# A change to a kernel

A Trainium2 kernel in raw Bass. Each change is traced through the code before it is run; then its result is given, and at the end why.

## The inputs

From the reference program:

~~~python
D_MODEL = 1024
BATCH = 1
SEQ = 512
DEPTH = 1
DEC_BATCH = 1
DEC_SEQ = 64
PAST_LEN = 512
CHUNK = 64
HEAD_DIM = 64
SWA_HEADS = 8
SWA_KV_HEADS = 2
SWA_GROUP = SWA_HEADS // SWA_KV_HEADS
WINDOW = 128
WINDOW_CHUNKS = WINDOW // CHUNK
SB_HEADS = 8
SB_BLOCK = 128
N_BUCKETS = 32
MAX_DISTANCE = 128
D_FF = 4 * D_MODEL
EPS = 1e-6
NEG_INF = -1e30
SWA_Q = SWA_HEADS * HEAD_DIM
SWA_KV = SWA_KV_HEADS * HEAD_DIM
SB_W = SB_HEADS * HEAD_DIM
D_IN = SWA_Q + 2 * SWA_KV + 3 * SB_W + 2 * D_MODEL
SPLITS = (SWA_Q, SWA_Q + SWA_KV, SWA_Q + 2 * SWA_KV, SWA_Q + 2 * SWA_KV + SB_W,
          SWA_Q + 2 * SWA_KV + 2 * SB_W, SWA_Q + 2 * SWA_KV + 3 * SB_W)
kernel_name = "streaming_swa_sink_stickbreak_hybrid_step"
_drawn_inputs = setup_inputs
def setup_inputs(seed: int = 0) -> dict:
    key = jax.random.key(seed)
    ks = jax.random.split(key, 20)
    f = jnp.float32
    def nrm(k, shape, scale):
        return jax.random.normal(k, shape, f) * scale
    swa_cache = min(WINDOW, PAST_LEN)
    return {
        "x_prompt": nrm(ks[0], (BATCH, SEQ, D_MODEL), 1.0),
        "x_sample": nrm(ks[1], (DEC_BATCH, DEC_SEQ, D_MODEL), 1.0),
        "cache_swa_k": nrm(ks[2], (DEPTH, DEC_BATCH, swa_cache, SWA_KV_HEADS, HEAD_DIM), 1.0),
        "cache_swa_v": nrm(ks[3], (DEPTH, DEC_BATCH, swa_cache, SWA_KV_HEADS, HEAD_DIM), 1.0),
        "cache_sb_k": nrm(ks[4], (DEPTH, DEC_BATCH, PAST_LEN, SB_HEADS, HEAD_DIM), 1.0),
        "cache_sb_v": nrm(ks[5], (DEPTH, DEC_BATCH, PAST_LEN, SB_HEADS, HEAD_DIM), 1.0),
        "rel_bias_table": nrm(ks[6], (N_BUCKETS, SWA_HEADS), 0.1),
        "g_norm1": 1.0 + nrm(ks[7], (DEPTH, D_MODEL), 0.05),
        "w_in": nrm(ks[8], (DEPTH, D_MODEL, D_IN), D_MODEL ** -0.5),
        "swa_sinks": nrm(ks[9], (DEPTH, SWA_HEADS), 0.5),
        "w_proj_a": nrm(ks[10], (DEPTH, SWA_Q, D_MODEL), SWA_Q ** -0.5),
        "w_proj_b": nrm(ks[11], (DEPTH, SB_W, D_MODEL), SB_W ** -0.5),
        "w_out": nrm(ks[12], (DEPTH, D_MODEL, D_MODEL), D_MODEL ** -0.5),
        "g_norm2": 1.0 + nrm(ks[13], (DEPTH, D_MODEL), 0.05),
        "w_up": nrm(ks[14], (DEPTH, D_MODEL, D_FF), D_MODEL ** -0.5),
        "w_down": nrm(ks[15], (DEPTH, D_FF, D_MODEL), D_FF ** -0.5),
        "g_final": 1.0 + nrm(ks[16], (D_MODEL,), 0.05),
    }
def setup_inputs(seed=0):
    import zlib
    import numpy as np
    out = dict(_drawn_inputs(seed))
    spreads = {}
    factors = {'cache_sb_k': 2.857, 'rel_bias_table': 8.0, 'swa_sinks': 8.0}
    for name, (base, spread) in spreads.items():
        noise = np.random.default_rng([zlib.crc32(name.encode()), seed]).standard_normal(out[name].shape)
        drawn = base * np.exp(spread * noise) if base else spread * noise
        out[name] = __import__('jax').numpy.asarray(drawn.astype(out[name].dtype))
    for name, factor in factors.items():
        out[name] = (out[name] * factor).astype(out[name].dtype)
    return out
~~~

## The kernel

This version passes the check below. Parts that the changes do not touch are left out, as marked.

~~~python
from contextlib import ExitStack
import numpy as np
import concourse.bass as bass
from concourse import mybir
F32 = mybir.dt.float32
F32R = mybir.dt.float32r
BF16 = mybir.dt.bfloat16
I32 = mybir.dt.int32
ALU = mybir.AluOpType
ACT = mybir.ActivationFunctionType
P = 128
D = 1024
KT = D // P
SEQ, NEW = 512, 64
TOK = SEQ + NEW
HALF = TOK // 2
TT = SEQ // P
PAST, WIN, CH = 512, 128, 64
HD, SBH, SWH, KVH = 64, 8, 8, 2
# ... lines 20 to 24 left out
QKV = 18
QA, KA, VA, QB, KB, VB = 0, 4, 5, 6, 10, 14
# ... lines 27 to 29 left out
SBW = 1408
# ... lines 31 to 33 left out
def build(nc, x_prompt, x_sample, cache_swa_k, cache_swa_v, cache_sb_k, cache_sb_v, rel_table, g1, w_in, sinks,
          w_pa, w_pb, w_out, g2, w_up, w_down, gf, consts, onehot, y_prompt, y_sample, p_swa_k, p_swa_v,
          p_sb_k, p_sb_v, s_swa_k, s_swa_v, s_sb_k, s_sb_v):
    with ExitStack() as ctx:
        def sem(name):
            return ctx.enter_context(nc.semaphore(name))
        base = -(-nc.sbuf_base // 64) * 64
        def at(name, shape, dt, off):
            return nc.alloc_sbuf_tensor_at(name, shape, dt, offset=base + off)
        top = [0]
        def keep(name, shape, dt=F32):
            size = int(np.prod(shape[1:])) * (2 if dt == BF16 else 4)
            t = at(name, shape, dt, top[0])
# ... lines 47 to 53 left out
        xoff = top[0]
# ... lines 55 to 74 left out
        wk = top[0]
        def work(name, shape, off, dt=F32):
            return at(name, shape, dt, wk + off)
        qkvT = work("qkvT", [P, QKV, TOK], 0)
        sp_hi = work("sp_hi", [P, SBW], 32256, F32R)
        sp_lo = work("sp_lo", [P, SBW], 37888, F32R)
        oa_hi = work("oa_hi", [P, 4, TOK], 43520, F32R)
        oa_lo = work("oa_lo", [P, 4, TOK], 43520 + 9216, F32R)
        gate = work("gate", [P, KT, TOK], 43520)
        m_a = work("m_a", [P, KT, TOK], 61952)
        ob_hi = work("ob_hi", [P, 4, TOK], 80384, F32R)
# ... lines 86 to 94 stand in the diff
        kR = work("kR", [P, TT + 1, 512], 80384)
        ckR = work("ckR", [P, 4, 512], 90624)
        bias = work("bias", [P, SWH, 2 * P], 61952)
        s_sw = work("s_sw", [P, 2, 2, 2 * P], 70144)
        pT = work("pT", [P, 2, 4, P], 74240)
        ka_st = work("ka_st", [HD, KVH, KEYS], 80384)
        vaR = work("vaR", [P, 6, P], 86016)
        kaR = work("kaR", [P, 2, P], 93440)
        ckaR = work("ckaR", [P, P], 94464)
        frow = work("frow", [SWH, RELS], 94976)
        oneh = work("oneh", [NB, RELS], 97024)
# ... lines 106 to 121 left out
        pan = ctx.enter_context(nc.psum_tensor("pan", [P, 2, 2, 512], F32))
        att = ctx.enter_context(nc.psum_tensor("att", [P, 4, 512], F32))
        x_spill = nc.dram_tensor("x_spill", [P, KT, TOK], F32, kind="Internal").ap()
        toep = nc.dram_tensor("toep", [SWH, P, RELS], F32, kind="Internal").ap()
        raw_in = [sem("raw_in0"), sem("raw_in1")]
        w_hi_ready, w_lo_ready = sem("w_hi_ready"), sem("w_lo_ready")
        tile_out = sem("tile_out")
        tile_taken = sem("tile_taken")
        x_in, xs_in = [sem("x_in0"), sem("x_in1")], sem("xs_in")
        ident_in, grow_in, const_in = sem("ident_in"), sem("grow_in"), sem("const_in")
        consts_ready = sem("consts_ready")
        gcol_out, gcol_ready = sem("gcol_out"), sem("gcol_ready")
        xT_out, xT_ready, h_hi_ready, h_ready = sem("xT_out"), sem("xT_ready"), sem("h_hi_ready"), sem("h_ready")
        ss_ready, ss_out, mean_ready, root_ready, rtok_ready = sem("ss_ready"), sem("ss_out"), sem("mean_ready"), sem("root_ready"), sem("rtok_ready")
        rrep_ready, rms_out, rms_ready = sem("rrep_ready"), sem("rms_out"), sem("rms_ready")
        spilled = sem("spilled")
        frow_out, frow_ready, toep_out, bias_in = sem("frow_out"), sem("frow_ready"), sem("toep_out"), sem("bias_in")
        ca_in = sem("ca_in")
        va_out, va_rows = sem("va_out"), sem("va_rows")
        sw_staged, sc_out, max_ready = sem("sw_staged"), sem("sc_out"), sem("max_ready")
        negm_ready, snk_ready, exp_ready, den_ready, rden_ready = sem("negm_ready"), sem("snk_ready"), sem("exp_ready"), sem("den_ready"), sem("rden_ready")
        p_ready, pT_out, pT_ready, swo_out, swo_hi, swo_taken = sem("p_ready"), sem("pT_out"), sem("pT_ready"), sem("swo_out"), sem("swo_hi"), sem("swo_taken")
        rows_out, vrows_ready, krows_ready = sem("rows_out"), sem("vrows_ready"), sem("krows_ready")
# ... lines 145 to 151 stand in the diff
        sq_ready, sq_added, h2_hi_ready, h2_ready = sem("sq_ready"), sem("sq_added"), sem("h2_hi_ready"), sem("h2_ready")
        uf_ready, u_hi_ready, u_ready = sem("uf_ready"), sem("u_hi_ready"), sem("u_ready")
        xo_out, xo_ready, gf_in, y_ready_v, y_ready_a = sem("xo_out"), sem("xo_ready"), sem("gf_in"), sem("y_ready_v"), sem("y_ready_a")
        zero_ready, newton = sem("zero_ready"), sem("newton")
        stored = sem("stored")
        def sw_cols(t):
            return slice(0, WIN + NEW) if t == TT else slice(P, 2 * P) if t == 0 else slice(0, 2 * P)
        def proj_tile(n):
            return 4 * (n // 4) + 2 * (n % 2) + (n // 2) % 2
        def halves(ap):
            return ap.rearrange("p (h t) -> p h t", h=2)
# ... lines 163 to 166 left out
        def first_panel(b):
            return b * 4 + 2
        def slot4(j):
            return (j + 2) % 4
        BANK = {"A": 0, "B": 512, "C": 1024}
        PROMPT_W = {"A": 512, "B": 512, "C": 384}
        SAMPLE_W = {"A": 512, "B": 512, "C": 256}
        PROMPT_KB = {0: (0, 0, 0, 512), 1: (2, 1024, 128, 384), 2: (1, 512, 256, 256), 3: (1, 768, 256, 256)}
        SAMPLE_KB = {0: (0, 0), 1: (0, 256), 2: (1, 512), 3: (1, 768), 4: (2, 1024)}
        PROMPT_ORDER, SAMPLE_ORDER = "BCA", "CBA"
# ... lines 177 to 179 left out
        def _(sp_):
            def load(slot, d, view, free):
                if free is not None:
                    sp_.wait_ge(w_lo_ready, free)
                for h in range(2):
                    sp_.dma_start(raw[:, slot, 4 * h:4 * h + 4, :], view(h)).then_inc(raw_in[slot], 16)
            def wide(w, c):
                v = w.rearrange("(k p) n -> p k n", p=P)
                return lambda h: v[:, 4 * h:4 * h + 4, bass.ts(c, 256)]
# ... lines 189 to 191 left out
            for part in range(2):
                cols = slice(part * D // 2, (part + 1) * D // 2)
# ... lines 194 to 205 left out
            sp_.dma_start(bias[:], bass.AP(toep.tensor, P - 1, [[RELS - 1, P], [P * RELS, SWH], [1, 2 * P]])).then_inc(bias_in, 16)
# ... lines 207 to 215 left out
            for rows, prompt, sample in ((kaR[:, 0, :], p_swa_k, None), (vaR[:, TT - 1, :], p_swa_v, None)):
                sp_.dma_start(prompt, rows).then_inc(stored, 16)
# ... lines 218 to 229 left out
            for rows, prompt, sample in ((kR, p_sb_k, s_sb_k), (vR, p_sb_v, s_sb_v)):
                sp_.dma_start(prompt.rearrange("(t p) n -> p t n", p=P), rows[:, 0:TT, :]).then_inc(stored, 16)
                sp_.dma_start(sample, rows[0:NEW, TT, :]).then_inc(stored, 16)
            with sp_.Fori(0, 3) as i:
# ... lines 234 to 239 left out
            sp_.wait_ge(sbo_taken, 10)
# ... lines 241 to 245 left out
            with sp_.Fori(0, 4) as c:
                for d in range(4):
                    load(1 - d % 2, None, (lambda h, c=c, d=d: w_up.rearrange("(k p) n -> p k n", p=P)
                                           [:, 4 * h:4 * h + 4, bass.ts(c * 4 + d, 256)]), c * 16 + 48 + 2 * d)
                for d in range(4):
                    load(1 - d % 2, None, (lambda h, c=c, d=d: w_down.rearrange("(c k p) n -> c p k n", p=P, k=KT)
                                           [bass.ds(c, 1), :, 4 * h:4 * h + 4, d * 256:(d + 1) * 256]
                                           .rearrange("c p k n -> (c p) k n")), c * 16 + 56 + 2 * d)
            for t in range(TT):
                sp_.wait_ge((y_ready_v, y_ready_a)[t % 2], t // 2 + 1)
                sp_.dma_start(y_prompt[t * P:(t + 1) * P, :], x_out[:, t, :]).then_inc(stored, 16)
            sp_.wait_ge(y_ready_v, 3)
            sp_.dma_start(y_sample, x_out[0:NEW, TT, :]).then_inc(stored, 16)
            sp_.wait_ge(stored, (6 + 4 + TT + 1) * 16)
        @block.gpsimd
        def _(pool):
            def split(slot, rs, j, ready):
                pool.wait_ge(w_hi_ready, ready)
                nc.gpsimd.tensor_tensor(w_lo[:, slot, :, :], raw[:, rs, :, j * P:(j + 1) * P],
# ... lines 265 to 279 stand in the diff
        @block.scalar
        def _(act):
            def round_w(panel, j, loads):
                act.wait_ge(raw_in[1 - j // 2], loads * 32)
                act.wait_ge(tile_out, 2 * panel - 6)
                nc.scalar.activation(w_hi[:, slot4(j), :, :], raw[:, 1 - j // 2, :, (j % 2) * P:(j % 2 + 1) * P],
                                     ACT.Copy).then_inc(w_hi_ready, 1)
            def round_at(n):
                act.wait_ge(raw_in[n // 2 % 2], (n // 4 + 1) * 32)
                act.wait_ge(tile_out, 2 * n - 6)
                nc.scalar.activation(w_hi[:, n % 4, :, :], raw[:, n // 2 % 2, :, (n % 2) * P:(n % 2 + 1) * P], ACT.Copy).then_inc(w_hi_ready, 1)
            def round_next(b, j):
                round_w(first_panel(b) + 4 + j, j, b + 2 + (j // 2))
# ... lines 293 to 311 left out
            for k in range(KT):
                act.wait_ge(xT_ready, k + 1)
                nc.scalar.activation(a_hi[:, k, :], xT[:, k, :], ACT.Copy, scale=gcol[:, k:k + 1]).then_inc(h_hi_ready, 1)
                if k in (1, 3, 5, 7):
                    squares(k // 2, (TT, 0, 1, 2)[k // 2])
                if k in (4, 6):
                    act.wait_ge(raw_in[0], 32)
                    nc.scalar.activation(w_hi[:, k // 2 - 2, :, :], raw[:, 0, :, (k // 2 - 2) * P:(k // 2 - 1) * P], ACT.Copy).then_inc(w_hi_ready, 1)
# ... lines 320 to 324 left out
            nc.scalar.activation(frow[:], pan[0:SWH, 1, 0, 0:RELS], ACT.Copy).then_inc(frow_ready, 1)
            act.wait_ge(raw_in[1], 32)
            for j in range(2):
                nc.scalar.activation(w_hi[:, 2 + j, :, :], raw[:, 1, :, j * P:(j + 1) * P], ACT.Copy).then_inc(w_hi_ready, 1)
            for n in range(4, 11):
                round_at(n)
            for i in range(2):
                for q in range(2):
                    def g(n):
                        return i * 10 + (5 * q + n)
                    def exps(n):
# ... lines 336 to 338 left out
                        for e in range(2):
                            nc.scalar.activation(s_sw[0:w, r, e, ks], s_sw[0:w, r, e, ks], ACT.Exp, bias=negm[0:w, r, e:e + 1],
                                                 accum_out=den[0:w, r, e:e + 1])
                        nc.scalar.activation(snk[0:w, r, :], snk[0:w, r, :], ACT.Exp).then_inc(exp_ready, 1)
                    def take_pT(n):
                        t, r = SW_ORDER[n], (5 * q + n) % 2
                        act.wait_ge(pT_out, g(n) + 1)
                        if t == TT:
                            for kb, kn in ((0, P), (1, NEW)):
                                last = nc.scalar.activation(pT[0:kn, r, 2 * kb:2 * kb + 2, 0:NEW],
                                                            att[0:kn, 2, kb * 256:kb * 256 + 256].rearrange("p (e n) -> p e n", e=2)[:, :, 0:NEW], ACT.Copy)
                        else:
                            lo = 256 if t == 0 else 0
                            last = nc.scalar.activation(pT[:, r, lo // P:, :].rearrange("p a n -> p (a n)"), att[:, 2, lo:], ACT.Copy)
# ... lines 353 to 368 left out
            for j in range(4):
                act.wait_ge(ckT_out, j + 1)
                nc.scalar.activation(cKT[:, j, :], att[:, 2 + j % 2, :], ACT.Copy).then_inc(ckT_ready, 1)
            round_at(21)
            for t in range(TT + 1):
                n = width(t)
                act.wait_ge(rows_out, TT + 2 + t)
                nc.scalar.activation(vR[0:n, t, :], att[0:n, t % 2, :], ACT.Copy).then_inc(vrows_ready, 1)
            def sb_logs(u, order, wid):
                for n, bank in enumerate(order):
                    cs = slice(BANK[bank], BANK[bank] + wid[bank])
                    act.wait_ge(nabs_ready, u * 3 + n + 1)
                    nc.scalar.activation(sp[:, cs], sp[:, cs], ACT.Exp).then_inc(e_ready, 1)
                    if n:
                        ln(u, n - 1, order, wid)
                ln(u, 2, order, wid)
            def ln(u, n, order, wid):
                cs = slice(BANK[order[n]], BANK[order[n]] + wid[order[n]])
                act.wait_ge(e_ready, u * 3 + n + 1)
                nc.scalar.activation(sp[:, cs], sp[:, cs], ACT.Ln, bias=1.0).then_inc(l_ready, 1)
            def sb_weights(u, order, wid):
                for n, bank in enumerate(order):
# ... lines 391 to 411 stand in the diff
                    round_next(i + 5, 2 * q)
                    if q == 0 and with_gates:
# ... lines 414 to 425 stand in the diff
                nc.scalar.activation(a_hi[:, proj_tile(n), :], mg[:, n % 2, 1, :], ACT.Copy).then_inc(m_hi_ready, 1)
                if n % 2:
                    round_next(9, n // 2)
            for n in range(KT):
                act.wait_ge(tile_taken, 2 * (first_panel(10) + n) + 2)
                nc.scalar.activation(h_hi[:, n, :], xT[:, n, :], ACT.Copy, scale=gcol[:, KT + n:KT + n + 1]).then_inc(h2_hi_ready, 1)
                act.wait_ge(sq_added, n + 1)
                nc.scalar.activation(sq[:, n % 2, :], xT[:, n, :], ACT.Square).then_inc(sq_ready, 1)
                round_next(10 + n // 4, n % 4)
            def root(n):
                act.wait_ge(mean_ready, n)
                nc.scalar.activation(rtok[:, 0:TT + 1], ss[:, 0:TT + 1], ACT.Sqrt).then_inc(root_ready, 1)
            def up_body(c, i, norm=False):
                for j in range(4):
# ... lines 440 to 443 left out
                    nc.scalar.activation(a_hi[:, i * 4 + j, :], up_f[:, j % 2, :], ACT.Copy).then_inc(u_hi_ready, 1)
# ... lines 445 to 447 left out
            with act.Fori(0, 3) as c:
                with act.Fori(0, 2) as i:
                    for j in range(4):
                        round_next(c * 4 + i + 14, j)
                with act.Fori(0, 2) as i:
                    up_body(c + 1, i)
            act.preload_act_table(ACT.Sqrt)
            for n in range(KT):
                if n < 4:
                    round_next(26, n)
                act.wait_ge(tile_taken, 2 * (first_panel(26) + n) + 2)
# ... lines 459 to 463 left out
            for t in (1, 3):
                nc.scalar.activation(x_out[:, t, :], x_out[:, t, :], ACT.Copy, scale=rtok[:, t:t + 1]).then_inc(y_ready_a, 1)
        @block.vector
        def _(dve):
# ... lines 468 to 484 left out
            def h_low(k):
                dve.wait_ge(h_hi_ready, k + 1)
                dve.wait_ge(xT_ready, k + 1)
                nc.vector.scalar_tensor_tensor(out=a_lo[:, k, :], in0=xT[:, k, :], scalar=gcol[:, k:k + 1],
                                               in1=a_hi[:, k, :].bitcast(F32), op0=ALU.mult, op1=ALU.subtract).then_inc(h_ready, 1)
# ... lines 490 to 496 left out
            def token_rms(n, spread=True):
# ... lines 498 to 506 left out
                nc.vector.scalar_tensor_tensor(out=rtok[:, cols], in0=corr[:, cols], scalar=1.5, in1=rtok[:, cols],
                                               op0=ALU.add, op1=ALU.mult).then_inc(rtok_ready, 1)
# ... lines 509 to 516 left out
            nc.vector.tensor_scalar(ss[:, 0:TT + 1], ss[:, 0:TT + 1], 1.0 / D, EPS, ALU.mult, ALU.add).then_inc(mean_ready, 1)
# ... lines 518 to 551 left out
            for i in range(2):
                for q in range(2):
                    def g(n):
                        return i * 10 + (5 * q + n)
                    def scores(n):
# ... lines 557 to 570 left out
                        nc.vector.tensor_tensor(snk[0:w, r, :], negm[0:w, r, :], ns, ALU.subtract).then_inc(snk_ready, 1)
                    def norm(n):
# ... lines 573 to 575 left out
                        nc.vector.tensor_tensor(den[0:w, r, :], den[0:w, r, :], snk[0:w, r, :], ALU.add).then_inc(den_ready, 1)
# ... lines 577 to 582 left out
                    def outputs(n):
# ... lines 584 to 589 left out
                        for e in range(2):
                            cols = oa_hi[e * HD:(e + 1) * HD, i * 2 + q, c0:c0 + w]
                            last = nc.vector.tensor_tensor(oa_lo[e * HD:(e + 1) * HD, i * 2 + q, c0:c0 + w],
                                                           att[0:HD, 3, e * P:e * P + w], cols.bitcast(F32), ALU.subtract)
# ... lines 594 to 622 left out
            def sb_sums(u, order, wid):
                for n, bank in enumerate(order):
                    w = wid[bank]
                    cs = slice(BANK[bank], BANK[bank] + w)
                    dve.wait_ge(z_out, u * 3 + (n + 1))
                    nc.vector.tensor_scalar(sp[:, cs].bitcast(I32), att[:, BANK[bank] // 512, 0:w].bitcast(I32), SIGN, None,
                                            ALU.bitwise_or).then_inc(nabs_ready, 1)
                for n, bank in enumerate(order):
                    w = wid[bank]
                    cs = slice(BANK[bank], BANK[bank] + w)
                    dve.wait_ge(l_ready, u * 3 + (n + 1))
                    nc.vector.scalar_tensor_tensor(out=sp[:, cs], in0=att[:, BANK[bank] // 512, 0:w], scalar=0.0, in1=sp[:, cs],
                                                   op0=ALU.max, op1=ALU.add).then_inc(sp_ready, 1)
                    dve.wait_ge(sp_ready, u * 3 + (n + 1))
                    nc.vector.tensor_copy(sp_hi[:, cs], sp[:, cs]).then_inc(sp_hi_ready, 1)
                    dve.wait_ge(sp_hi_ready, u * 3 + (n + 1))
                    nc.vector.tensor_tensor(sp_lo[:, cs], sp[:, cs], sp_hi[:, cs].bitcast(F32), ALU.subtract).then_inc(sp_split, 1)
            for u in range(2):
                sb_sums(u, SAMPLE_ORDER, SAMPLE_W)
                for n in range(4 * u, 4 * u + 4):
                    dve.wait_ge(tile_out, 2 * first_panel(4) + n + 1)
                    nc.vector.tensor_copy(halves(m_a[:, proj_tile(n), :]), pan_out(n % 2)).then_inc(tile_taken, 1)
                dve.wait_ge(sbo_hi, u + 1)
# ... lines 646 to 671 stand in the diff
                                        ALU.subtract).then_inc(m_ready, 1)
            dve.wait_ge(ma_gated, KT)
            dve.wait_ge(gate_ready, 2 * KT)
            for n in range(KT):
                dve.wait_ge(tile_out, 2 * first_panel(9) + n + 1)
                nc.vector.tensor_tensor(halves(mg[:, n % 2, 0, :]), pan_out(n % 2), halves(gate[:, proj_tile(n), :]), ALU.mult).then_inc(tile_taken, 1)
                dve.wait_ge(tile_taken, 2 * first_panel(9) + n + 1)
                nc.vector.tensor_tensor(mg[:, n % 2, 1, :], mg[:, n % 2, 0, :], m_a[:, proj_tile(n), :], ALU.add).then_inc(mf_ready, 1)
                if n:
                    m_low(n - 1)
            m_low(KT - 1)
            nc.vector.memset(sq_sum[:], 0.0).then_inc(sq_added, 2)
            dve.wait_ge(x_back, 16)
            for n in range(KT):
                dve.wait_ge(tile_out, 2 * (first_panel(10) + n) + 2)
                nc.vector.tensor_tensor(halves(xT[:, n, :]), pan_out(n % 2), halves(xT[:, n, :]), ALU.add).then_inc(tile_taken, 2)
                dve.wait_ge(h2_hi_ready, n + 1)
                nc.vector.scalar_tensor_tensor(out=h_lo[:, n, :], in0=xT[:, n, :], scalar=gcol[:, KT + n:KT + n + 1],
                                               in1=h_hi[:, n, :].bitcast(F32), op0=ALU.mult, op1=ALU.subtract).then_inc(h2_ready, 1)
                dve.wait_ge(sq_ready, n + 1)
                dve.wait_ge(sq_added, n + 2)
                nc.vector.tensor_tensor(sq_sum[:], sq_sum[:], sq[:, n % 2, :], ALU.add).then_inc(sq_added, 1)
            def mean(n):
                dve.wait_ge(ss_out, n)
                nc.vector.tensor_scalar(ss[:, 0:TT], att[:, 0, 0:TT], 1.0 / D, EPS, ALU.mult, ALU.add)
                nc.vector.tensor_scalar(ss[0:NEW, TT:TT + 1], att[0:NEW, 0, TT:TT + 1], 1.0 / D, EPS, ALU.mult, ALU.add).then_inc(mean_ready, 1)
            mean(1)
            token_rms(2)
            def up_body(c, i):
                for j in range(4):
                    dve.wait_ge(tile_out, 2 * (first_panel(c * 4 + i + 12) + j) + 2)
                    nc.vector.tensor_tensor(halves(up_t[:, j % 2, :]), pan_out(j % 2), halves(rms[:]), ALU.mult).then_inc(tile_taken, 2)
                    dve.wait_ge(tile_taken, 2 * (first_panel(c * 4 + i + 12) + j) + 2)
# ... lines 705 to 707 left out
                    nc.vector.tensor_tensor(a_lo[:, i * 4 + j, :], up_f[:, j % 2, :], a_hi[:, i * 4 + j, :].bitcast(F32),
                                            ALU.subtract).then_inc(u_ready, 1)
            for i in range(2):
                up_body(0, i)
            with dve.Fori(0, 3) as c:
                with dve.Fori(0, 2) as i:
                    for j in range(4):
                        dve.wait_ge(tile_out, 2 * (first_panel(c * 4 + i + 14) + j) + 2)
                        nc.vector.tensor_tensor(halves(xT[:, i * 4 + j, :]), pan_out(j % 2), halves(xT[:, i * 4 + j, :]), ALU.add).then_inc(tile_taken, 2)
                with dve.Fori(0, 2) as i:
# ... lines 718 to 727 left out
            for n in range(KT):
                dve.wait_ge(tile_out, 2 * (first_panel(26) + n) + 2)
                nc.vector.tensor_tensor(halves(xT[:, n, :]), pan_out(n % 2), halves(xT[:, n, :]), ALU.add).then_inc(tile_taken, 2)
                dve.wait_ge(sq_ready, KT + n + 1)
                dve.wait_ge(sq_added, 11 + n)
                nc.vector.tensor_tensor(sq_sum[:], sq_sum[:], sq[:, n % 2, :], ALU.add).then_inc(sq_added, 1)
# ... lines 734 to 743 left out
        def _(pe):
            def mm3(out, wh, wl, xh, xl, first, last):
                for n, (w, x) in enumerate(((wh, xh), (wh, xl), (wl, xh))):
                    for h in range(2):
                        got = nc.tensor.matmul(out[:, h, 0:HALF], w, x[:, h * HALF:(h + 1) * HALF],
                                               start=first and n == 0, stop=last and n == 2)
                return got
            def panel(number, slot, buf, hi, lo, ks=range(KT), part=(0, KT), ready=None, taken=True):
                if part[0] == 0:
                    pe.wait_ge(w_lo_ready, number + 1)
                    if taken:
                        pe.wait_ge(tile_taken, 2 * number - 2)
                for n in range(*part):
# ... lines 757 to 759 left out
                    got = mm3(pan[:, buf, :, :], w_hi[:, slot, k, :], w_lo[:, slot, k, :], hi[:, k, :], lo[:, k, :], n == 0, n == KT - 1)
                if part[1] == KT:
                    got.then_inc(tile_out, 2)
            def half_panel(number, c2, slot, hi, lo, last=None):
                if c2 == 0:
                    pe.wait_ge(w_lo_ready, number + 1)
                pe.wait_ge(tile_taken, 2 * number - 1 + c2)
                for k in range(4):
                    if last and k == 3:
                        pe.wait_ge(*last)
                    got = mm3(pan[:, c2, :, :], w_hi[:, slot, 4 * c2 + k, :], w_lo[:, slot, 4 * c2 + k, :], hi[:, k, :], lo[:, k, :], k == 0, k == 3)
                got.then_inc(tile_out, 1)
            pe.wait_ge(ident_in, 16)
            for k in range(KT):
# ... lines 774 to 777 left out
                for t in range(TT + 1):
# ... lines 779 to 781 left out
                    got = nc.tensor.transpose(att_wide(k % 2)[:, t * P:t * P + n], x_rows[0:n, t, k * P:(k + 1) * P], ident[0:n, 0:n])
                got.then_inc(xT_out, 1)
# ... lines 784 to 789 left out
            def spread_rms(n, rep):
                pe.wait_ge(rrep_ready, n)
                for t in range(TT + 1):
                    w = width(t)
                    got = nc.tensor.matmul(att_wide(0)[:, t * P:t * P + w], rep[0:w, t, :], ident[0:w, 0:w], start=True, stop=True)
                got.then_inc(rms_out, 1)
# ... lines 796 to 814 left out
            for i in range(2):
                for q in range(2):
                    def g(n):
                        return i * 10 + (5 * q + n)
                    def scores(n):
# ... lines 820 to 826 left out
                        for e in range(2):
                            got = nc.tensor.matmul(att[0:w, r, e * 256 + ks.start:e * 256 + ks.stop],
                                                   (qkvT[0:HD], qa_odd)[e][:, 2 * i + q, t * P:t * P + w], ka_st[:, i, k0:k0 + ks.stop - ks.start], start=True, stop=True)
                        got.then_inc(sc_out, 1)
                    def key_blocks(t):
                        return [(0, TT, P), (1, TT + 1, NEW)] if t == TT else [(1, 0, P)] if t == 0 else [(0, t - 1, P), (1, t, P)]
                    def transpose_p(n):
# ... lines 834 to 838 left out
                        for kb, _, kn in key_blocks(t):
                            for e in range(2):
                                c = (2 * kb + e) * P
                                got = nc.tensor.transpose(att[0:kn, 2, c:c + w], s_sw[0:w, r, e, kb * P:kb * P + kn], ident[0:w, 0:w])
                        got.then_inc(pT_out, 1)
                    def values(n):
# ... lines 845 to 849 left out
                        for m, (kb, vt, kn) in enumerate(blocks):
                            got = nc.tensor.matmul(att[0:HD, 3, 0:256].rearrange("p (e n) -> p e n", e=2)[:, :, 0:w],
                                                   vaR[0:kn, vt, i * HD:(i + 1) * HD], pT[0:kn, r, 2 * kb:2 * kb + 2, 0:w], start=m == 0, stop=m == len(blocks) - 1)
                        got.then_inc(swo_out, 1)
# ... lines 854 to 876 left out
            def rows(first, t, bank):
                n = width(t)
                for f in range(4):
                    got = nc.tensor.transpose(att[0:n, bank, f * P:(f + 1) * P], qkvT[:, first + f, t * P:t * P + n], ident[:])
                got.then_inc(rows_out, 1)
# ... lines 882 to 888 left out
            for j in range(4):
                if j >= 2:
                    pe.wait_ge(ckT_ready, j - 1)
                for k in range(4):
                    got = nc.tensor.transpose(att[:, 2 + j % 2, k * P:(k + 1) * P], ckR[:, k, j * P:(j + 1) * P], ident[:])
                got.then_inc(ckT_out, 1)
# ... lines 895 to 901 left out
            def acc(out, lhsT, rhs, start=False, stop=False):
                return nc.tensor.matmul(out, lhsT, rhs, start=start, stop=stop, skip_group_check=True)
            def sample_scores(u):
                rows = slice(u * HD, (u + 1) * HD)
                acc(att[:, 2, 0:4 * NEW], ident_b[:], smask[:], start=True)
                for h in range(4):
                    got = acc(att[0:NEW, 2, h * NEW:(h + 1) * NEW], qkvT[rows, KB + h, SEQ:TOK], qkvT[rows, QB + h, SEQ:TOK], stop=h == 3)
                got.then_inc(z_out, 1)
                for kbs in ((2, 3), (0, 1)):
                    for kb in kbs:
                        bank, c = SAMPLE_KB[kb]
                        for h in range(4):
                            got = acc(att[:, bank, c % 512 + h * NEW:c % 512 + (h + 1) * NEW], cKT[rows, h, kb * P:(kb + 1) * P],
                                      qkvT[rows, QB + h, SEQ:TOK], start=kb % 2 == 0 and h == 0, stop=kb % 2 == 1 and h == 3)
                    got.then_inc(z_out, 1)
            def tails(u, order, banks):
                for n, bank in enumerate(order):
                    pe.wait_ge(sp_split, u * 3 + (n + 1))
                    for out, terms in banks[bank]:
                        for m, (matrix, lo, c, w) in enumerate(terms):
                            for part in (sp_hi, sp_lo):
                                got = acc(out[:, lo:lo + w], matrix[:], part[:, c:c + w], stop=m == len(terms) - 1 and part is sp_lo)
                    got.then_inc(tail_out, 1)
            sample_tails = {bank: [] for bank in "ABC"}
            for kb in (4, 3, 2, 1, 0):
                bank, c = SAMPLE_KB[kb]
                sample_tails["ABC"[bank]].append((att[:, bank, c % 512:c % 512 + 256],
                                                  [(suffix if k2 == kb else neg_ones, 0, SAMPLE_KB[k2][1], 256) for k2 in range(kb, 5)]))
            prompt_tails = {bank: [] for bank in "ABC"}
            for kb in (3, 2, 1, 0):
                bank, c, q0, w = PROMPT_KB[kb]
                prompt_tails["ABC"[bank]].append((att[:, bank, c % 512:c % 512 + w],
                                                  [(suffix if k2 == kb else neg_ones, PROMPT_KB[k2][2] - q0, PROMPT_KB[k2][1], PROMPT_KB[k2][3])
                                                   for k2 in range(kb, 4)]))
            for u in range(2):
# ... lines 937 to 940 left out
                else:
                    pe.wait_ge(a_ready, 3)
                sample_scores(u)
                half_panel(18 + 2 * u, 0, slot4(2 * u), oa_hi, oa_lo)
                half_panel(18 + 2 * u, 1, slot4(2 * u), oa_hi, oa_lo)
                half_panel(19 + 2 * u, 0, slot4(2 * u + 1), oa_hi, oa_lo)
                tails(u, SAMPLE_ORDER, sample_tails)
                half_panel(19 + 2 * u, 1, slot4(2 * u + 1), oa_hi, oa_lo)
                pe.wait_ge(a_ready, 3 * u + 3)
                if u:
                    pe.wait_ge(sbo_taken, u)
                for h in range(4):
                    c = (2 * h + u) * HD
                    for kb in range(5):
                        v = vR[:, TT, c:c + HD] if kb == 4 else cV[:, kb, c:c + HD]
                        k0 = SAMPLE_KB[kb][1] + h * NEW
# ... lines 957 to 979 stand in the diff
                    panel(number, slot4(2 * q), 0, a_hi, a_lo)
# ... lines 981 to 992 stand in the diff
                half_panel(first_panel(9) + n // 2, n % 2, slot4(n // 2), ob_hi, ob_lo, last=(sbo_taken, 10) if n == 0 else None)
            pe.wait_ge(tile_taken, 2 * first_panel(10) - 1)
            for j in range(4):
                panel(first_panel(10) + j, slot4(j), j % 2, a_hi, a_lo, ks=[proj_tile(n) for n in range(KT)], ready=(m_ready, 0) if j == 0 else None)
            for j in range(4):
                panel(first_panel(11) + j, slot4(j), j % 2, a_hi, a_lo)
            def feature_sums(n):
                for t in range(TT + 1):
                    w = width(t)
                    got = nc.tensor.matmul(att[0:w, 0, t:t + 1], sq_sum[:, t * P:t * P + w], ones1[:], start=True, stop=True)
                got.then_inc(ss_out, 1)
            panel(first_panel(12), slot4(0), 0, h_hi, h_lo, ready=(h2_ready, 0))
            pe.wait_ge(sq_added, 10)
            feature_sums(1)
            panel(first_panel(12) + 1, slot4(1), 1, h_hi, h_lo)
            spread_rms(2, rrep2)
            for j in range(2, 8):
                panel(first_panel(12) + j, slot4(j % 4), j % 2, h_hi, h_lo)
            with pe.Fori(0, 3) as c:
                with pe.Fori(0, 2) as i:
                    for j in range(4):
                        panel(first_panel(c * 4 + i + 14) + j, slot4(j), j % 2, a_hi, a_lo, ready=(u_ready, c * 8) if j == 0 else None)
                with pe.Fori(0, 2) as i:
                    for j in range(4):
                        panel(first_panel(c * 4 + i + 16) + j, slot4(j), j % 2, h_hi, h_lo)
            def x_rows_out(n):
                pe.wait_ge(tile_taken, 2 * (first_panel(26) + n) + 2)
                if n >= 2:
                    pe.wait_ge(xo_ready, n - 1)
                for t in range(TT + 1):
                    w, b0 = width(t), 2 * (n % 2)
                    out = att[:, b0, t * P:(t + 1) * P] if t < TT else att[0:NEW, b0 + 1, 0:P]
                    got = nc.tensor.transpose(out, xT[:, n, t * P:t * P + w], ident[:])
                got.then_inc(xo_out, 1)
            for n in range(KT):
                panel(first_panel(26) + n, slot4(n % 4), n % 2, a_hi, a_lo, ready=(u_ready, 24) if n == 0 else None)
# ... lines 1029 to 1070 left out
~~~

## The check

Each version is built for the chip and then run in the instruction-level simulator with its race detector on. The run must end, and the outputs must be finite and agree with the reference within bounds. A version can fail by a data race, a semaphore race, a deadlock, NaN or inf, wrong values, a read of memory that it has not written, or a refusal by the build. The simulator fills memory that was never written with NaN and refuses most reads of bytes that still belong to an earlier tile.

## Change 1, to the kernel above

~~~diff
--- before.py
+++ after.py
@@ -86,9 +86,10 @@
         ob_lo = work("ob_lo", [P, 4, TOK], 80384 + 9216, F32R)
         sp = work("sp", [P, SBW], 8192)
         cV = work("cV", [P, 4, 512], 0)
-        k_st = work("k_st", [P, SEQ], 0)
-        q_st = work("q_st", [P, SEQ], 2048)
-        v_st = work("v_st", [P, TT, P], 4096)
+        k_st = [at("k_st0", [P, SEQ], F32R, xoff + 10240), at("k_st1", [P, SEQ], F32R, xoff + 12288)]
+        q_hi = [at("q_hi0", [P, SEQ], F32R, xoff + 14336), work("q_hi1", [P, SEQ], 0, F32R)]
+        q_lo = [at("q_lo0", [P, SEQ], F32R, xoff + 16384), work("q_lo1", [P, SEQ], 2048, F32R)]
+        v_st = work("v_st", [P, TT, 2, 2, HD], 4096, F32R)
         vR = at("vR", [P, TT + 1, 512], F32, xoff)
         cKT = at("cKT", [P, 4, PAST], F32, xoff + 10240)
         qa_odd = at("qa_odd", [HD, 4, TOK], F32, xoff)
@@ -145,7 +146,9 @@
         csb_in, ckT_out, ckT_ready = sem("csb_in"), sem("ckT_out"), sem("ckT_ready")
         z_out, nabs_ready, e_ready, l_ready = sem("z_out"), sem("nabs_ready"), sem("e_ready"), sem("l_ready")
         sp_ready, sp_hi_ready, sp_split, tail_out, a_ready = sem("sp_ready"), sem("sp_hi_ready"), sem("sp_split"), sem("tail_out"), sem("a_ready")
-        sbo_out, sbo_hi, sbo_taken, sb_staged, v_staged = sem("sbo_out"), sem("sbo_hi"), sem("sbo_taken"), sem("sb_staged"), sem("v_staged")
+        sbo_out, sbo_hi, sbo_taken = sem("sbo_out"), sem("sbo_hi"), sem("sbo_taken")
+        kq_hi_ready, kq_ready, v_hi_ready, v_ready = sem("kq_hi_ready"), sem("kq_ready"), sem("v_hi_ready"), sem("v_ready")
+        a_hi_ready, a_split, ob_low, obt_ready = sem("a_hi_ready"), sem("a_split"), sem("ob_low"), sem("obt_ready")
         gate_ready, ma_gated = sem("gate_ready"), sem("ma_gated")
         mf_ready, m_hi_ready, m_ready = sem("mf_ready"), sem("m_hi_ready"), sem("m_ready")
         x_back = sem("x_back")
@@ -265,15 +268,32 @@
                                         w_hi[:, slot, :, :].bitcast(F32), ALU.subtract).then_inc(w_lo_ready, 1)
             split(0, 0, 0, 1)
             split(1, 0, 1, 2)
-            with pool.Fori(0, 7) as b:
-                for j in range(4):
+            def split_body(b, js):
+                for j in js:
                     split(slot4(j), 1 - j // 2, j % 2, first_panel(b) + j + 1)
+            def stage_low(i, q):
+                pool.wait_ge(kq_hi_ready, i * 2 + (q + 1))
+                own, other = slice(q * HD, (q + 1) * HD), slice((1 - q) * HD, (2 - q) * HD)
+                nc.gpsimd.tensor_tensor(k_st[q][other], qkvT[own, i + KB, 0:SEQ], k_st[q][own].bitcast(F32), ALU.subtract)
+                nc.gpsimd.tensor_tensor(q_lo[q][own], qkvT[own, i + QB, 0:SEQ], q_hi[q][own].bitcast(F32), ALU.subtract)
+                nc.gpsimd.tensor_tensor(q_lo[q][other], qkvT[own, i + QB, 0:SEQ], q_hi[q][own].bitcast(F32), ALU.subtract).then_inc(kq_ready, 1)
+            with pool.Fori(0, 5) as b:
+                split_body(b, range(4))
+            split_body(5, (0, 1, 2))
+            stage_low(0, 0)
+            split_body(5, (3,))
+            stage_low(0, 1)
+            for q in range(2):
+                split_body(6, (2 * q, 2 * q + 1))
+                stage_low(1, q)
             with pool.Fori(7, 9) as b:
                 for j in range(4):
-                    split(slot4(j), 1 - j // 2, j % 2, first_panel(b) + j + 1)
+                    split_body(b, (j,))
                     pool.wait_ge(gate_ready, (b - 7) * 4 + j + 1)
                     nc.gpsimd.tensor_tensor(m_a[:, (b - 7) * 4 + j, :], m_a[:, (b - 7) * 4 + j, :],
                                             gate[:, (b - 7) * 4 + j, :], ALU.mult).then_inc(ma_gated, 1)
+                    if j % 2:
+                        stage_low(b - 5, j // 2)
             with pool.Fori(9, BODIES) as b:
                 for j in range(4):
                     split(slot4(j), 1 - j // 2, j % 2, first_panel(b) + j + 1)
@@ -391,21 +411,29 @@
                     act.wait_ge(tail_out, u * 3 + n + 1)
                     nc.scalar.activation(sp[:, BANK[bank]:BANK[bank] + wid[bank]], att[:, BANK[bank] // 512, 0:wid[bank]],
                                          ACT.Exp).then_inc(a_ready, 1)
+            def stage_high(i, q):
+                own, other = slice(q * HD, (q + 1) * HD), slice((1 - q) * HD, (2 - q) * HD)
+                nc.scalar.activation(k_st[q][own], qkvT[own, i + KB, 0:SEQ], ACT.Copy)
+                nc.scalar.activation(q_hi[q][own], qkvT[own, i + QB, 0:SEQ], ACT.Copy)
+                nc.scalar.activation(q_hi[q][other], qkvT[own, i + QB, 0:SEQ], ACT.Copy).then_inc(kq_hi_ready, 1)
             for u in range(2):
                 sb_logs(u, SAMPLE_ORDER, SAMPLE_W)
                 round_next(4, 2 * u)
+                if u:
+                    stage_high(0, 0)
                 sb_weights(u, SAMPLE_ORDER, SAMPLE_W)
                 round_next(4, 2 * u + 1)
                 act.wait_ge(sbo_out, u + 1)
                 act.wait_ge(stored, (6 + 4) * 16)
                 nc.scalar.activation(ob_hi[u * HD:(u + 1) * HD, :, SEQ:TOK], att[0:HD, 3, 0:4 * NEW].rearrange("p (h n) -> p h n", h=4),
                                      ACT.Copy).then_inc(sbo_hi, 1)
+            stage_high(0, 1)
             def sigmoids(i):
                 for j in range(4):
                     act.wait_ge(tile_taken, 2 * (first_panel(i + 5) + j) + 2)
                     gt = gate[:, (i % 2) * 4 + j, :]
                     nc.scalar.activation(gt, gt, ACT.Sigmoid).then_inc(gate_ready, 1)
-            def sb_pair(i, with_gates):
+            def sb_pair(i, with_gates=True, stage=True):
                 for q in range(2):
                     u = i * 2 + (2 + q)
                     sb_logs(u, PROMPT_ORDER, PROMPT_W)
@@ -414,12 +442,20 @@
                         sigmoids(i - 1)
                         act.preload_act_table_set("natural_log_exp_and_others")
                     sb_weights(u, PROMPT_ORDER, PROMPT_W)
+                    for bank in PROMPT_ORDER:
+                        nc.scalar.activation(sp_hi[:, BANK[bank]:BANK[bank] + PROMPT_W[bank]], att[:, BANK[bank] // 512, 0:PROMPT_W[bank]],
+                                             ACT.Exp).then_inc(a_hi_ready, 1)
                     round_next(i + 5, 2 * q + 1)
+                    if stage:
+                        stage_high(i + 1, q)
                     act.wait_ge(sbo_out, u + 1)
-                    nc.scalar.activation(ob_hi[q * HD:(q + 1) * HD, i, 0:SEQ], att[0:HD, 3, :], ACT.Copy).then_inc(sbo_hi, 1)
-            sb_pair(0, False)
-            with act.Fori(1, 4) as i:
-                sb_pair(i, True)
+                    own = slice(q * HD, (q + 1) * HD)
+                    nc.scalar.activation(ob_hi[own, i, 0:SEQ], att[0:HD, 3, :], ACT.Copy).then_inc(sbo_hi, 1)
+                    nc.scalar.activation(ob_lo[own, i, 0:SEQ], att[HD:P, 3, :], ACT.Copy).then_inc(ob_low, 1)
+            sb_pair(0, with_gates=False)
+            with act.Fori(1, 3) as i:
+                sb_pair(i)
+            sb_pair(3, stage=False)
             sigmoids(3)
             for n in range(KT):
                 act.wait_ge(mf_ready, n + 1)
@@ -646,26 +682,34 @@
                 dve.wait_ge(stored, (6 + 4) * 16)
                 nc.vector.tensor_tensor(ob_lo[u * HD:(u + 1) * HD, :, SEQ:TOK], att[0:HD, 3, 0:4 * NEW].rearrange("p (h n) -> p h n", h=4),
                                         ob_hi[u * HD:(u + 1) * HD, :, SEQ:TOK].bitcast(F32), ALU.subtract).then_inc(sbo_taken, 1)
-            def stage(i):
-                nc.vector.tensor_copy(k_st[:], qkvT[:, i + KB, 0:SEQ])
-                nc.vector.tensor_copy(q_st[:], qkvT[:, i + QB, 0:SEQ]).then_inc(sb_staged, 1)
-            stage(0)
             for part in range(2):
                 with dve.Fori(2 * part, 2 * part + 2) as i:
-                    nc.vector.tensor_copy(v_st[:], vR[:, 0:TT, bass.ts(i, P)]).then_inc(v_staged, 1)
                     if part:
                         dve.wait_ge(ma_gated, i * 4 - 4)
                     for q in range(2):
                         u = i * 2 + (2 + q)
-                        sb_sums(u, PROMPT_ORDER, PROMPT_W)
-                        if q:
-                            stage((i + 1) % 4)
-                        for j in range(2 * q, 2 * q + 2):
+                        w = i * 2 + q
+                        def take_gate(j):
                             dve.wait_ge(tile_out, 2 * (first_panel(i + 5) + j) + 2)
                             nc.vector.tensor_tensor(halves(gate[:, (i - 2 * part) * 4 + j, :]), pan_out(j % 2), halves(rms[:]), ALU.mult).then_inc(tile_taken, 2)
+                        sb_sums(u, PROMPT_ORDER, PROMPT_W)
+                        take_gate(2 * q)
+                        if q == 0:
+                            v = vR[:, 0:TT, bass.ts(i, P)].rearrange("p t (e n) -> p t e n", e=2)
+                            nc.vector.tensor_copy(v_st[:, :, :, 0, :], v).then_inc(v_hi_ready, 1)
+                            dve.wait_ge(v_hi_ready, i + 1)
+                            nc.vector.tensor_tensor(v_st[:, :, :, 1, :], v, v_st[:, :, :, 0, :].bitcast(F32), ALU.subtract).then_inc(v_ready, 1)
+                        for n, bank in enumerate(PROMPT_ORDER):
+                            cs = slice(BANK[bank], BANK[bank] + PROMPT_W[bank])
+                            dve.wait_ge(a_hi_ready, w * 3 + (n + 1))
+                            nc.vector.tensor_tensor(sp_lo[:, cs], sp[:, cs], sp_hi[:, cs].bitcast(F32), ALU.subtract).then_inc(a_split, 1)
+                        take_gate(2 * q + 1)
+                        own = slice(q * HD, (q + 1) * HD)
                         dve.wait_ge(sbo_hi, u + 1)
-                        nc.vector.tensor_tensor(ob_lo[q * HD:(q + 1) * HD, i, 0:SEQ], att[0:HD, 3, :],
-                                                ob_hi[q * HD:(q + 1) * HD, i, 0:SEQ].bitcast(F32), ALU.subtract).then_inc(sbo_taken, 1)
+                        nc.vector.tensor_tensor(sp[own, 0:SEQ], att[0:HD, 3, :], ob_hi[own, i, 0:SEQ].bitcast(F32), ALU.subtract).then_inc(obt_ready, 1)
+                        dve.wait_ge(obt_ready, w + 1)
+                        dve.wait_ge(ob_low, w + 1)
+                        nc.vector.tensor_tensor(ob_lo[own, i, 0:SEQ], sp[own, 0:SEQ], ob_lo[own, i, 0:SEQ].bitcast(F32), ALU.add).then_inc(sbo_taken, 1)
             def m_low(n):
                 dve.wait_ge(m_hi_ready, n + 1)
                 nc.vector.tensor_tensor(a_lo[:, proj_tile(n), :], mg[:, n % 2, 1, :], a_hi[:, proj_tile(n), :].bitcast(F32),
@@ -957,23 +1001,23 @@
                         got = nc.tensor.matmul(att[0:HD, 3, h * NEW:(h + 1) * NEW], v, sp[:, k0:k0 + NEW], start=kb == 0, stop=kb == 4)
                 got.then_inc(sbo_out, 1)
             def prompt_scores(q):
-                rows = slice(q * HD, (q + 1) * HD)
-                def qk(kb, out, q0, **flags):
-                    return acc(out, k_st[rows, kb * P:(kb + 1) * P], q_st[rows, q0:SEQ], **flags)
+                def qk(kb, out, q0, start=False, stop=False):
+                    acc(out, k_st[q][:, kb * P:(kb + 1) * P], q_hi[q][:, q0:SEQ], start=start)
+                    return acc(out, k_st[q][:, kb * P:(kb + 1) * P], q_lo[q][:, q0:SEQ], stop=stop)
                 strict = mask2[:, P:2 * P]
                 qk(2, att[:, 1, 0:256], 256, start=True)
                 acc(att[:, 1, 0:P], ident_b[:], strict)
                 acc(att[:, 1, 256:512], ident_b[:], mask2[:])
-                qk(3, att[:, 1, 384:512], 384, stop=True).then_inc(z_out, 1)
+                qk(3, att[:, 1, 256:512], 256, stop=True).then_inc(z_out, 1)
                 qk(1, att[:, 2, 0:384], 128, start=True)
                 acc(att[:, 2, 0:P], ident_b[:], strict, stop=True).then_inc(z_out, 1)
                 qk(0, att[:, 0, :], 0, start=True)
                 acc(att[:, 0, 0:P], ident_b[:], strict, stop=True).then_inc(z_out, 1)
             pe.wait_ge(tile_taken, 44)
             with pe.Fori(0, 4) as i:
-                pe.wait_ge(sb_staged, i + 1)
                 for q in range(2):
                     u = i * 2 + (2 + q)
+                    pe.wait_ge(kq_ready, i * 2 + (q + 1))
                     pe.wait_ge(a_ready, u * 3)
                     prompt_scores(q)
                     number = first_panel(i + 5) + 2 * q
@@ -981,12 +1025,15 @@
                     panel(number + 1, slot4(2 * q + 1), 1, a_hi, a_lo, part=(0, 4))
                     tails(u, PROMPT_ORDER, prompt_tails)
                     panel(number + 1, slot4(2 * q + 1), 1, a_hi, a_lo, part=(4, KT))
-                    pe.wait_ge(a_ready, u * 3 + 3)
                     pe.wait_ge(sbo_taken, u)
-                    pe.wait_ge(v_staged, i + 1)
-                    for kb in range(TT):
-                        c, q0 = PROMPT_KB[kb][1] + (P if kb == 3 else 0), kb * P
-                        got = acc(att[0:HD, 3, q0:SEQ], v_st[:, kb, q * HD:(q + 1) * HD], sp[:, c:c + SEQ - q0], start=kb == 0, stop=kb == TT - 1)
+                    pe.wait_ge(v_ready, i + 1)
+                    for n, kbs in enumerate(((2, 3), (1,), (0,))):
+                        pe.wait_ge(a_split, i * 6 + (3 * q + n + 1))
+                        for kb in kbs:
+                            _, c, q0, w = PROMPT_KB[kb]
+                            v = v_st[:, kb, q].rearrange("p a n -> p (a n)")
+                            acc(att[:, 3, q0:SEQ], v, sp_hi[:, c:c + w], start=kb == 2)
+                            got = acc(att[:, 3, q0:SEQ], v, sp_lo[:, c:c + w], stop=kb == 0)
                     got.then_inc(sbo_out, 1)
             pe.wait_ge(sbo_taken, 8)
             for n in range(KT):
~~~

### Trace

1. Hunks in order.
- H1: `k_st`, `q_hi`, `q_lo` become F32R pairs; `k_st0/1`, `q_hi0`, `q_lo0` at xoff+10240..18432; `q_hi1`, `q_lo1` at wk+0, wk+2048; `v_st` [P,4,2,2,64] at wk+4096.
- H2: drops `sb_staged`, `v_staged`; adds eight semaphores.
- H3: Pool loop regrouped; `stage_low` waits `kq_hi_ready`, raises `kq_ready`.
- H4: ScalarE `stage_high`, called inside and after the sample loop.
- H5: second Exp into `sp_hi` (`a_hi_ready`), `ob_lo` copy from `att[HD:P, 3]` (`ob_low`), last pair peeled.
- H6: VectorE stages `v_st` hi/lo, splits weights (`a_split`), builds `ob_lo` through `sp`.
- H7: `qk` is two 128-row matmuls; block 3 widened to 256 columns; waits `kq_ready`.
- H8: values matmuls into all 128 partitions of bank 3.

2. Space. `cKT` is 4·512·4 = 8192 bytes at xoff+10240, ending 18432; the four 2048-byte tiles fill it exactly. `v_st` is 4·256·4 = 4096 bytes, wk+4096..8192, stopping at `sp`. `cV` covers wk+0..8192. `qkvT` tiles are 2304 bytes; QB=6 begins at 13824, beyond these aliases. Nothing grows.

3. Are `cKT` and `cV` still read when overwritten? `stage_high(0, 0)` follows `sb_logs(1)`, which waited `nabs_ready>=6`, behind `z_out>=6`, the end of `sample_scores(1)`, last reader of `cKT`. `stage_high(0, 1)` writes `q_hi1` after `act.wait_ge(sbo_out, 2)`, the last `cV` read. `q_lo1` follows through `kq_hi_ready>=2`. `v_st` is written after `dve.wait_ge(sbo_hi, 2)`, also behind `sbo_out` 2. Both aliases close.

4. Staging reuse. `stage_high(i+1, q)` follows `sb_logs(u)`, so `prompt_scores(q)` of unit u has ended; those scores waited `kq_ready`, so Pool's reads of `k_st[q][own]` are done. `kq_hi_ready` reaches 2+6 = 8; Pool waits 1,2, then 3,4, then b=7: 5,6, b=8: 7,8. PE waits i·2+q+1, 1..8. Counts agree.

5. Liveness on Pool. `split_body(5,(0,1,2))` needs `w_hi_ready` 23,24,25. `round_next(4,0)` rounds panel 22 (count 23), (4,1) 24, (4,2) 25; `stage_high(0,0)` comes next, with (4,3) giving 26. PE's `tile_taken>=44` depends only on panels 18..21. In `sb_pair(0)`: round(5,0)=27, round(5,1)=28 waits `tile_out>=48` (panel 23), then `stage_high(1,0)`; Pool's order is 27, 28, `stage_low(1,0)`. Last trip: b=8, j=3 needs `gate_ready>=8` from `sigmoids(1)` in pair 2, q=0, needing `tile_taken>=60` (panel 29, unit 5), already passed. VectorE's `ma_gated>=4` at i=2 needs Pool b=7, j=3: `w_hi_ready` 34, from round(6,3) in pair 1. At i=3, `ma_gated>=8` needs 38, from pair 2. `take_gate(2q)` precedes PE's `v_ready` wait, and needs only panel `number`. No cycle appears.

6. Pool operands. `stage_low` reads `qkvT[own]` and writes `k_st[q][other]`, 64 partitions away. The Trainium skill, GPSIMD Engine Reference, gives each core its own 16 partitions for ordinary compute; whether a shifted output is refused it does not say. Inside `pool.Fori(7, 9)` and `act.Fori(1, 3)` the slice `qkvT[own, i + KB]` with q=1 joins a start partition of 64 to a register index. The passing code uses `ob_hi[q * HD:(q + 1) * HD, i, 0:SEQ]` in that form on ScalarE and VectorE, but staged full-partition copies of k and q before; on Pool the form is new. A refusal is possible and not decided by the printed lines. Within `stage_low` the three ops write disjoint bytes and read only ScalarE's output, guarded by the wait.

7. Values. K holds hi in one half, lo in the other; q_hi duplicated gives kh·qh+kl·qh, q_lo gives the rest: the full product. Block 3 now adds scores in columns 256:384 over `mask2[:, 0:P]`, the masked half; its contents are left out. Bank 3: kb=2 with `start` clears the bank's bits on all quadrants, writes 256:512; kb=3 adds; kb=1 overwrites 128:256 and adds above; kb=0 overwrites 0:128. Widths 256,256,384,512 match. Partitions 0:64 hold v_hi·a, 64:128 v_lo·a; `ob_lo` = (att_hi − ob_hi) + att_lo. The sums are right.

8. PSUM banks. The second Exp reads banks 1,2,0 on ScalarE. PE's next scores wait `a_ready>=u*3`, which counts only `sb_weights`. However PE first ran the values matmuls of the previous unit, behind `a_split` up to 3(w+1), behind `a_hi_ready`; so the second Exp has ended. In bank 3, ScalarE reads `att[HD:P]` (quadrants 2,3) while VectorE reads `att[0:HD]` (quadrants 0,1) after `sbo_hi`. The Trainium skill, PSUM page, allows different quadrants of one bank at once. PE's next write waits `sbo_taken>=u`, raised after `ob_low` and `obt_ready`. This closes, provided the detector goes by quadrant.

9. `sp_hi` and `sp_lo`. The second Exp for bank B writes `sp_hi[:, 512:1024]` after all of `sb_weights`, so after `tail_out>=u*3+3`; all tails have read. VectorE's `sp_lo` write follows `a_hi_ready`. Its read of `sp[:, cs]` waits `a_hi_ready`, not `a_ready`; the increment sits on a later ScalarE instruction of a strict FIFO queue, and the second Exp touches no bytes the first wrote. Next unit's `sp_hi` copy by VectorE follows `sbo_hi`, behind `sbo_out`, so values matmuls have ended.

10. `sp[own, 0:SEQ]` as scratch. It overwrites bank A columns; VectorE's earlier reads (`a_split` op) are ordered through `a_split`→PE→`sbo_out`→`sbo_hi`. Then the add reads `sp[own, 0:SEQ]` and raises `sbo_taken`. The next VectorE instructions are `sb_sums` of the next unit: writes of B, C, then A at `sp[:, 0:512]`, each waiting only `z_out`. Is that write ordered after the read? `z_out` comes from scores that PE issues after `kq_ready` and `a_ready`; its last `sbo_taken` wait was for u, the previous unit, not u+1. So no semaphore links them: a same-engine write after read, with two VectorE ops between. The queue is strict FIFO, and the skill's warning concerns read after write. The reads come first in a pipeline, so the bytes are safe on the chip; a strict detector could still flag it.

11. `ob_lo` first use. ScalarE writes `ob_lo[own, i, 0:SEQ]`, aliasing `ckR`, after `stored>=160` and `sbo_out`; VectorE reads it after `ob_low>=w+1`. `v_st` for i+1 is rewritten after `sbo_hi` of unit 2i+3. The removed `v_staged`, `sb_staged` and `a_ready` waits are replaced by `v_ready`, `kq_ready`, `a_split`. `sbo_taken` still ends at 10.

12. Weighing. No fault is certain: counts, aliases and accumulation all close. Possible ones, by order met: a build refusal of Pool's shifted, register-indexed operands in step 6; a race report on the scratch `sp` of step 10 or bank 3. The riskiest new access is `stage_high(0, 0)` over `cKT`, closed by `act.wait_ge(nabs_ready, u * 3 + n + 1)` at 6. The version is expected to pass.

Verdict before the run: it passes the check (chance of passing: 57 in 100).

### Result

The version failed with a data race.

~~~text
RaceCondition: Serialization hazard (Pool instruction with Q7 core 4 writing SBUF partitions 64-79 then Pool instruction with Q7 core 0 writing SBUF partitions 64-79): the earlier instruction is Pool instruction #30 and engine Pool is only synchronized with Pool instructions through #27 when the current instruction issues; two Q7 cores both reading, or both writing, the same 16 SBUF partitions at the same time can corrupt data and hang the Pool engine (seen on trn2 hardware). Make the Pool engine wait for the earlier instruction's completion before it issues the current one.
Earlier instruction:
I-446 :  PL TensorTensor wait:S[w_hi_ready]>=25 out=[dt.float32r@w_lo_50_set:[[4096, 128], [1, 1024]]] in=[dt.float32@raw_51_set:[[4096, 128], [256, 8], [1, 128]], dt.float32@w_hi_49_set:[[4096, 128], [1, 1024]]] op=AluOpType.subtract  update:S[w_lo_ready]++1
Current instruction:
I-448 :  PL TensorTensor wait:S[kq_hi_ready]>=1 out=[dt.float32r@k_st0_85_set+32768:[[512, 64], [1, 512]]] in=[dt.float32@qkvT_74_set+5760:[[10368, 64], [1, 512]], dt.float32@k_st0_85_set:[[512, 64], [1, 512]]] op=AluOpType.subtract 
~~~

## Trying a fix

Earlier instruction #30 (I-446, `w_hi_ready` 25) is the third split of `split_body(5, (0, 1, 2))`. It covers 128 partitions, so core 4 writes 64-79. The current one, I-448, is the `k_st[q][other]` subtract of `stage_low(0, 0)`. Its output starts at partition 64, so core 0 writes 64-79. Pool is synchronised only through #27, and `kq_hi_ready` tells nothing of #30. The new `other` and `q=1` `own` slices set this off. Every `stage_low` has it on both sides: cores 0-3 write 64-127 at `q=0` and read them at `q=1`, against cores 4-7 of the neighbouring full-width operation. Inside `stage_low` each range keeps its core. A repair must complete the preceding Pool operation at entry and `stage_low` at exit; waits there keep the staging layout.

~~~diff
--- before.py
+++ after.py
@@ -272,5 +272,6 @@
                 for j in js:
                     split(slot4(j), 1 - j // 2, j % 2, first_panel(b) + j + 1)
-            def stage_low(i, q):
+            def stage_low(i, q, last, count):
+                pool.wait_ge(last, count)
                 pool.wait_ge(kq_hi_ready, i * 2 + (q + 1))
                 own, other = slice(q * HD, (q + 1) * HD), slice((1 - q) * HD, (2 - q) * HD)
@@ -278,13 +279,14 @@
                 nc.gpsimd.tensor_tensor(q_lo[q][own], qkvT[own, i + QB, 0:SEQ], q_hi[q][own].bitcast(F32), ALU.subtract)
                 nc.gpsimd.tensor_tensor(q_lo[q][other], qkvT[own, i + QB, 0:SEQ], q_hi[q][own].bitcast(F32), ALU.subtract).then_inc(kq_ready, 1)
+                pool.wait_ge(kq_ready, i * 2 + (q + 1))
             with pool.Fori(0, 5) as b:
                 split_body(b, range(4))
             split_body(5, (0, 1, 2))
-            stage_low(0, 0)
+            stage_low(0, 0, w_lo_ready, first_panel(5) + 3)
             split_body(5, (3,))
-            stage_low(0, 1)
+            stage_low(0, 1, w_lo_ready, first_panel(5) + 4)
             for q in range(2):
                 split_body(6, (2 * q, 2 * q + 1))
-                stage_low(1, q)
+                stage_low(1, q, w_lo_ready, first_panel(6) + 2 * q + 2)
             with pool.Fori(7, 9) as b:
                 for j in range(4):
@@ -294,5 +296,5 @@
                                             gate[:, (b - 7) * 4 + j, :], ALU.mult).then_inc(ma_gated, 1)
                     if j % 2:
-                        stage_low(b - 5, j // 2)
+                        stage_low(b - 5, j // 2, ma_gated, (b - 7) * 4 + j + 1)
             with pool.Fori(9, BODIES) as b:
                 for j in range(4):
~~~

Entry waits are `w_lo_ready` 25, 26, 28, 30, then `ma_gated` 2, 4, 6, 8; each is the count reached by the preceding Pool operation. Exit waits are `kq_ready` 1 to 8, so the next split cannot overlap the shifted cores. All awaited increments come from Pool work already issued, so no deadlock cycle is added. What remains is a hidden fault later on, chiefly the reuse of `sp` as scratch or the shared bank 3 reads. Chance of passing: 69 in 100.

The patched version failed with a data race.

~~~text
RaceCondition: Single-core race (core 0)
WRITE(sp_83) without proper synchronization with prior op READ(sp_83) which is DVE instruction #412, but this WRITE is only synchronized with DVE instructions through #411.
Prior Instruction I-2404 : DVE TensorTensor out=[dt.float32r@ob_lo_82_set:R[DVE_tmp_2405][[2304, 64], [1, 512]]] in=[dt.float32@sp_83_set:[[1408, 64], [1, 512]], dt.float32@ob_lo_82_set:R[DVE_tmp_2405][[2304, 64], [1, 512]]] op=AluOpType.add  update:S[sbo_taken]++1
Current Instruction I-2420 : DVE TensorScalarPtr wait:S[z_out]>=R[DVE_tmp_2417] out=[dt.int32@sp_83_set:[[1408, 128], [1, 512]]] in=[dt.int32@att_set:[[2048, 128], [1, 512]], -2147483648] op0=AluOpType.bitwise_or reverse0=False op1=AluOpType.bypass reverse1=False apply_transpose=False is_tensor_scalar_addr=False is_scalar_tensor_tensor=False is_tensor_tensor_scan=False negate_second_output=False  update:S[nabs_ready]++1
~~~

### A second try, on top of the first

The Pool race is gone; the run stops at a VectorE fault that it hid. Step 10 met this pair but took queue order as enough. The prior instruction, #412 (I-2404), is the final add of a `q=0` unit: it reads scratch `sp[own, 0:SEQ]` on partitions 0-63 and raises `sbo_taken`. The current I-2420 is the `nabs_ready` operation of the next `sb_sums`. Its 512-column write at offset 0 is bank A. VectorE is synchronised only through #411, the subtract it awaited by `obt_ready`; the current `z_out` wait does not cover #412, since PE waited only for `sbo_taken` `u`. The added scratch use set this off. VectorE must await `sbo_taken` `u + 1` before that write. A wait directly after the add serves both heads and the loop's wrap.

~~~diff
--- before.py
+++ after.py
@@ -713,4 +713,5 @@
                         dve.wait_ge(ob_low, w + 1)
                         nc.vector.tensor_tensor(ob_lo[own, i, 0:SEQ], sp[own, 0:SEQ], ob_lo[own, i, 0:SEQ].bitcast(F32), ALU.add).then_inc(sbo_taken, 1)
+                        dve.wait_ge(sbo_taken, u + 1)
             def m_low(n):
                 dve.wait_ge(m_hi_ready, n + 1)
~~~

The two sample units leave `sbo_taken` at 2, and prompt units `u` 2 to 9 raise it to 3 through 10, exactly `u + 1` each time. The wait follows its own increment, so it cannot block on another engine, and it orders the scratch read before every later bank A write. The first full prompt unit has already passed the detector, bank 3 included. Later trips, buffer reuse after the loop and the numerical comparison are still untested. Chance of passing: 80 in 100.

The patched version passed the check.

The runs confirm that the Pool race goes with the first try and the `sp` race with the second; the patched version was not run on a chip. The last wait orders more than needed: banks B and C do not touch `sp[own, 0:SEQ]`, yet their first writes now wait for the add. Step 10 had also allowed that "a strict detector could still flag it".

## Why change 1 failed

Two rules decide. Two Q7 cores may not both read, or both write, the same 16 partitions without a completion wait, even at different bytes; the Trainium skill, GPSIMD Engine Reference, says consecutive Pool instructions are no barrier. Before, full-width splits kept each core's partitions. Second, the check wants completion before a same-engine overwrite on VectorE; before, VectorE's `ob_lo` step never read `sp`. Whether cores meet on trn2 depends on timing.

The trace in hindsight. Step 6 saw the shift, "64 partitions away", but treated it only as a possible refusal. It closed with "write disjoint bytes and read only ScalarE's output, guarded by the wait", assuming that disjoint bytes suffice on Pool. Its reading that each core has its own fixed 16 partitions is false for a shifted operand, whose cores are counted from its start partition. It never looked at the neighbouring `split`, though step 5 had the order, and the page that it cited warns that cores run ahead across instructions. The build refused nothing. The writer of `qkvT`, which all three operations also read, is not printed, so "read only ScalarE's output" is unsupported.

Step 10 found the write after read on `sp` and the missing semaphore, then called the bytes safe by queue order. The second run reported exactly that pair. The check asks for the read to be complete; no run shows that a chip would overwrite those bytes too early.

Step 11 is incomplete: `ob_lo` starts at 89600, so it also overlaps `kR`, which ends at 90624.

Step 8's bank 3 code stands unchanged in the patched version. Step 12 named `stage_high(0, 0)` over `cKT` as the riskiest new access and listed races only on `sp` and bank 3: one of those was real, but the Pool pair that failed first was left out. Step 2's "Nothing grows" holds for the footprint only: `v_st` doubles from 2048 to 4096 bytes.

To carry over. When a change adds a GpSimd compute instruction with an operand, input or output, that starts on other partitions than its other operands or than those of the neighbouring Pool instructions, work out which core touches which 16 partitions in it and in the Pool instructions before and after. Where two different cores both read, or both write, the same 16 partitions, look for a Pool wait on the earlier instruction's completion, even where the bytes are disjoint; a read of what a different core wrote needs one too. When a buffer is borrowed as scratch, look for a wait between its last read and its next write, also on one engine.
